# A change to a kernel

A Trainium2 kernel in Tile. Each change is traced through the code before it is run; then its result is given, and at the end why.

## The inputs

From the reference program:

~~~python
D_MODEL = 2048
BATCH = 1
SEQ = 256
DEPTH = 1
DEC_BATCH = 1
DEC_SEQ = 32
PAST_LEN = 128
CHUNK = 64
Q_BLOCK = 128
N_MEM = 256
EPS = 1e-6
NEG_INF = -1e30
GLA_HEADS = 4
GLA_DK = 128
GLA_DV = 256
GLA_GATE_RANK = 16
GLA_GATE_NORM = 16.0
DIFF_HEADS = 4
DIFF_DH = 64
DIFF_DV = 128
MEM_HEADS = 4
MEM_DH = 128
REL_BUCKETS = 32
REL_MAX_DIST = 128
D_FF = 5504
GLA_QK = GLA_HEADS * GLA_DK
GLA_V = GLA_HEADS * GLA_DV
DIFF_QK = DIFF_HEADS * 2 * DIFF_DH
DIFF_V = DIFF_HEADS * DIFF_DV
MEM_W = MEM_HEADS * MEM_DH
MIX_WIDTH = GLA_V + DIFF_V + MEM_W
SPLITS = (GLA_QK, GLA_QK, GLA_V, GLA_V, GLA_GATE_RANK, DIFF_QK, DIFF_QK, DIFF_V, MEM_W)
IN_WIDTH = GLA_QK * 2 + GLA_V * 2 + GLA_GATE_RANK + DIFF_QK * 2 + DIFF_V + MEM_W
kernel_name = 'hybrid_gla_diffattn_memory_macaron_step'
_first_inputs = setup_inputs
_narrow_inputs = setup_inputs
~~~

The reference program's inputs, by name, type and shape:

~~~text
x_prompt: float32 [1, 256, 2048]
x_sample: float32 [1, 32, 2048]
mem_prompt: float32 [1, 256, 2048]
cache_diff_k: float32 [1, 1, 128, 4, 128]
cache_diff_v: float32 [1, 1, 128, 4, 128]
state_gla: float32 [1, 1, 4, 128, 256]
cache_mem_k: float32 [1, 1, 256, 4, 128]
cache_mem_v: float32 [1, 1, 256, 4, 128]
rel_bias_table: float32 [32, 4]
norm_ffn1: float32 [1, 2048]
w_ffn1_in: float32 [1, 2048, 11008]
w_ffn1_out: float32 [1, 5504, 2048]
norm_mix: float32 [1, 2048]
w_in: float32 [1, 2048, 5136]
w_gla_g2: float32 [1, 16, 512]
b_gla_g: float32 [1, 512]
gla_out_norm: float32 [1, 256]
diff_q_norm: float32 [1, 64]
diff_k_norm: float32 [1, 64]
diff_lambda: float32 [1, 4, 64]
diff_out_norm: float32 [1, 128]
mem_norm: float32 [1, 2048]
w_mem_kv: float32 [1, 2048, 1024]
mem_q_norm: float32 [1, 128]
mem_k_norm: float32 [1, 128]
w_o: float32 [1, 2048, 2048]
norm_ffn2: float32 [1, 2048]
w_ffn2_in: float32 [1, 2048, 11008]
w_ffn2_out: float32 [1, 5504, 2048]
norm_final: float32 [1, 2048]
~~~

## The kernel

This version passes the check below. Parts that the changes do not touch are left out, as marked.

~~~python
import math
from collections import deque
from contextlib import ExitStack
import concourse.bass as bass
import concourse.tile as tile
from concourse import mybir
from concourse.masks import make_identity
from concourse._compat import with_exitstack
F32 = mybir.dt.float32
F32R = mybir.dt.float32r
I32 = mybir.dt.int32
AF = mybir.ActivationFunctionType
ALU = mybir.AluOpType
AX = mybir.AxisListType
PSUM = bass.MemoryType.PSUM
DRAM = bass.MemoryType.DRAM
P = 128
NT = 288
D = 2048
# ... lines 20 to 24 left out
TT = ((0, 128), (128, 128), (256, 32))
ACT_SET = "natural_log_exp_and_others"
C_GQ, C_GK, C_GV, C_GR, C_GLR, C_DQ, C_DK, C_DV, C_MQ = 0, 512, 1024, 2048, 3072, 3088, 3600, 4112, 4624
# ... lines 28 to 39 left out
):
    nc = tc.nc
    pe, dve, act, sp = nc.tensor, nc.vector, nc.scalar, nc.sync
    def pool(name, bufs=1, **kw):
        return ctx.enter_context(tc.tile_pool(name=name, bufs=bufs, **kw))
    const = pool("const")
    wsp = pool("wsp", 5)
# ... lines 47 to 52 left out
    ps2 = pool("ps2", 1, space=PSUM)
    dram = pool("dram", 1, space=DRAM)
    def c4(name):
        return c4p.tile([P, 1024], F32, tag="c4", name=name)
    def s1(name):
        return ps1.tile([P, 512], F32, tag="s1", name=name)
    def s2(name):
        return ps2.tile([P, 2, 512], F32, tag="s2", name=name)
    def sm(name):
        return smp.tile([P, 32], F32, tag="sm", name=name)
    def sq2(name):
        return sqp.tile([P, 2, NT], F32, tag="sq", name=name)
    def mm(out, lhsT, rhs, start=True, stop=True):
        pe.matmul(out, lhsT, rhs, start=start, stop=stop)
    def tr(out, in_):
        k = in_.shape[0]
        pe.transpose(out, in_, ident[:k, :k])
    def tt(out, a, b, op):
        dve.tensor_tensor(out, a, b, op=op)
    def mul(out, a, b):
        dve.tensor_tensor(out, a, b, op=ALU.mult)
    def ts(out, a, s):
        dve.tensor_scalar(out, a, s, None, op0=ALU.mult)
    def stt(out, a, s, b, op0, op1):
        dve.scalar_tensor_tensor(out, a, s, b, op0=op0, op1=op1)
    def split(hi, lo, src):
        act.copy(hi, src)
        tt(lo, src, hi.bitcast(F32), ALU.subtract)
    def gscale(out, src, g):
        act.activation(out, src, AF.Copy, scale=g)
    def gsplit(hi, lo, src, g):
        gscale(hi, src, g)
        stt(lo, src, g, hi.bitcast(F32), ALU.mult, ALU.subtract)
# ... lines 86 to 88 left out
    def add_group(w, r0, nks, cols, nc_):
        for nk in nks:
            chunks.append((w, r0, nk, cols, nc_))
# ... lines 92 to 95 left out
    def add_ffn(wi, wo):
        F = NF * P
        for a, b in HALVES:
            f = a
            while f < b:
                if f + 1 < b:
                    add_group(wi, 0, [4] * 4, [f * P], 256)
                    add_group(wi, 0, [4] * 4, [F + f * P], 256)
                    f += 2
                else:
                    add_group(wi, 0, [4] * 4, [f * P, F + f * P], 128)
# ... lines 107 to 114 stand in the diff
    add_ffn(w_ffn1_in[0], w_ffn1_out[0])
    for kind, c0, g in MIX:
        if kind == "glr":
            add_group(w_in[0], 0, [16], [c0], 16)
        else:
            add_group(w_in[0], 0, [4] * 4, [c0 + g * 256], 256)
# ... lines 121 to 125 left out
    nxt = [0, 0, 0]
    def load_chunk(i):
        w, r0, nk, cols, nc_ = chunks[i]
        t = wsp.tile([P, 1024], F32, tag="ws", name=f"ws{i}")
        n = nc_ * len(cols)
        v = t[:, :nk * n].rearrange("p (k c) -> p k c", c=n)
        for j, c0 in enumerate(cols):
            sp.dma_start(v[:, :, j * nc_:(j + 1) * nc_],
                         w[r0:r0 + nk * P, c0:c0 + nc_].rearrange("(k p) c -> p k c", p=P))
# ... lines 135 to 143 left out
    def loads_to(i):
        while nxt[0] <= min(i, len(chunks) - 1):
            load_chunk(nxt[0])
            nxt[0] += 1
    def splits_to(i):
        while nxt[1] <= min(i, len(chunks) - 1):
            split_chunk(nxt[1])
            nxt[1] += 1
    def consume():
        i = nxt[2]
        nxt[2] += 1
# ... lines 155 to 157 left out
    class Thread:
        def __init__(self, lag):
            self.q, self.lag, self.ready = deque(), lag, 0
        def add(self, fn, mark=None, lag=None, delay=1):
            if not self.q:
                self.ready = max(self.ready, nxt[2] + delay)
            self.q.append((fn, mark, self.lag if lag is None else lag))
        def step(self):
            fn, mark, lag = self.q.popleft()
            fn()
# ... lines 168 to 191 stand in the diff
            t.step()
    def gemm(nchunk, xs, nblk=2):
        ps = psm.tile([P, 2, 512], F32, tag="m", name=f"m{nxt[2]}")
        k = 0
        for ci in range(nchunk):
            nk, (wh, wl) = consume()
            for part in range(2):
                for b in range(nblk):
                    cs = slice(b * P, (b + 1) * P)
                    o = ps[:, b, :NT]
                    for j in range(nk):
                        xh, xl = xs(k + j)
                        if part == 0:
                            mm(o, wh[:, j, cs], xh, ci == 0 and j == 0, False)
                            mm(o, wh[:, j, cs], xl, False, False)
                        else:
                            mm(o, wl[:, j, cs], xh, False, ci == nchunk - 1 and j == nk - 1)
            k += nk
            if ci < nchunk - 1:
                side()
        return ps
    fstack = [None]
    def open_ffn():
        st = ExitStack()
        fstack[0] = (st, st.enter_context(tc.tile_pool(name=f"h{nxt[2]}", bufs=1)),
                     st.enter_context(tc.tile_pool(name=f"ft{nxt[2]}", bufs=1)))
# ... lines 218 to 222 left out
    sp.dma_start(gmem, mem_norm.rearrange("o (r c) -> (o r) c", c=P))
    mems = []
    for j, n in enumerate((1, 3, 4, 4)):
        t = c4(f"mem{j}").rearrange("p (m c) -> p m c", c=512)
        src = mem_prompt[0, :, j * 512:(j + 1) * 512].rearrange("(m p) c -> p m c", p=P)
        if j == 0:
            sp.dma_start(t[:, :, :256], src[:, :, :256])
            loads_to(0)
            sp.dma_start(t[:, :, 256:], src[:, :, 256:])
        else:
# ... lines 233 to 238 stand in the diff
    exp_tables()
    ident = const.tile([P, P], F32, name="ident")
    make_identity(nc, ident)
    ones = const.tile([P, P], F32, name="ones")
    dve.memset(ones, 1.0)
    x_res = const.tile([P, KB, NT], F32, name="x_res")
    uh = const.tile([P, KB, NT], F32R, name="uh")
    ul = const.tile([P, KB, NT], F32R, name="ul")
    acc = const.tile([P, 2, NT], F32, name="acc")
    G = const.tile([P, G_N], F32, name="G")
    dkc = const.tile([P, 4, P], F32, name="dkc")
    dvc = const.tile([P, 512], F32, name="dvc")
    Bx = const.tile([P, 4, 384], F32, name="Bx")
    Bs = const.tile([P, 160], F32, name="Bs")
    lam = const.tile([P, 1], F32, name="lam")
    mkn = ft.tile([P, P], F32, name="mkn")
# ... lines 255 to 260 left out
    def rsq(out, src, n, rows=P, scale=1.0):
        w = src.shape[1]
        v, r, t = (sm(f"rs{k}")[:rows, :w] for k in range(3))
        dve.tensor_scalar(v, src, 1.0 / n, EPS, op0=ALU.mult, op1=ALU.add)
        act.activation(r, v, AF.Ln)
        act.activation(r, r, AF.Exp, scale=-0.5)
        mul(t, v, r)
        stt(t, t, -0.5 * scale, r, ALU.mult, ALU.mult)
        stt(out, t, 1.5 * scale, r, ALU.add, ALU.mult)
    T3 = (0, 128, 160)
    def tok_sums(ps, blocks):
        for t, t0 in enumerate(T3):
            for j, b in enumerate(blocks):
                mm(ps[:, t:t + 1], b[:, t0:t0 + P], ones[:, 0:1], j == 0, j == len(blocks) - 1)
    def diags(r, d):
        d = d.rearrange("p (t c) -> p t c", c=P)
        for t in range(3):
            ts(d[:, t, :], ident, r[:, t:t + 1])
        return d
    def tok_spread(ps, diag):
        for t, t0 in enumerate(T3):
            mm(ps[:, t0:t0 + P], ones, diag[:, t, :])
    fresh = [True]
    def prep_sq(i):
        if fresh[0]:
            act.activation(acc, x_res[:, 2 * i:2 * i + 2, :], AF.Square)
            fresh[0] = False
        else:
            sq = sq2("sq")
            act.activation(sq, x_res[:, 2 * i:2 * i + 2, :], AF.Square)
            tt(acc, acc, sq, ALU.add)
# ... lines 292 to 295 left out
    def later_R(name, tables=True):
        st = {}
        def a():
            if tables:
                exp_tables()
            ps = s1(f"ss_{name}")
            tok_sums(ps, [acc[:, 0, :], acc[:, 1, :]])
            st["r"] = sm(f"r_{name}")
            rsq(st["r"][:, 0:3], ps[:, 0:3], float(D))
            fresh[0] = True
            st["dg"] = diags(st["r"], sq2("dg").rearrange("p a c -> p (a c)")[:, :384])
        def b():
            ps = s1(f"sp_{name}")
            tok_spread(ps, st["dg"])
            R = const.tile([P, NT], F32, tag="R", name=f"R_{name}")
            act.copy(R, ps[:, :NT])
            Rt[0] = R
        t_main.add(a, delay=2)
        t_main.add(b, f"R_{name}")
    def Rb(n):
        return Rt[0].unsqueeze(1).to_broadcast([P, n, NT])
    hp = fstack[0][1]
    mTh = hp.tile([P, 22, NT], F32R, tag="hh", name="mTh").rearrange("p a t -> p (a t)")[:, :4096]
    mTl = hp.tile([P, 22, NT], F32R, tag="hl", name="mTl").rearrange("p a t -> p (a t)")[:, :4096]
    mTh = mTh.rearrange("p (k m) -> p k m", m=256)
    mTl = mTl.rearrange("p (k m) -> p k m", m=256)
    mss = sm("mss")
    mrs = sm("mrs")
    pt = s1("gT")
    tr(pt[:, :16], gmem)
    act.copy(G[:, :16], pt[:, :16])
    def mem_piece(i):
        j, q = divmod(i, 2)
        pv = s1(f"mt{i}").rearrange("p (k m) -> p k m", m=256)
# ... lines 330 to 333 left out
            kb = 2 * i + k
            gsplit(mTh[:, kb, :], mTl[:, kb, :], pv[:, k, :], gcol(G_MEM + kb))
    def mem_squares(j):
        for m in range(2):
            act.activation(mems[j][:, m, :], mems[j][:, m, :], AF.Square, accum_out=mss[:, 4 * m + j:4 * m + j + 1])
    def gains_a():
# ... lines 340 to 352 stand in the diff
        for b in range(2):
            for t, (t0, n) in enumerate(TT):
                c = (2 * o + b) * P
                tr(ps[:, b, t0:t0 + n], xtiles[half, t][:n, c:c + P])
        act.copy(x_res[:, 2 * i:2 * i + 2, :], ps[:, :, :NT])
        prep_u(i, G_F1)
        prep_sq(i)
    mkT_p, mv_p = {}, {}
    def mem_group(g):
        ps = psm.tile([P, 2, 512], F32, tag="m", name=f"mm{g}")
        if g == 0:
            mem_piece(0)
            splits_to(0)
            mem_piece(1)
            splits_to(1)
        for ci in range(8):
            nk, (wh, wl) = consume()
            for part in range(2):
                for m in range(2):
                    ms = slice(m * P, (m + 1) * P)
                    for j in range(nk):
                        k = 2 * ci + j
                        if part == 0:
                            mm(ps[:, m, :], mTh[:, k, ms], wh[:, j, :], k == 0, False)
                            mm(ps[:, m, :], mTl[:, k, ms], wh[:, j, :], False, False)
                        else:
                            mm(ps[:, m, :], mTh[:, k, ms], wl[:, j, :], False, k == 15)
            if g == 0:
                if ci < 6:
# ... lines 382 to 391 stand in the diff
            if ci < 7:
                side()
# ... lines 394 to 407 stand in the diff
        dve.reduce_sum(ks[:, 0:8], s.rearrange("p m (h d) -> p (m h) d", d=P), axis=AX.X)
        rsq(ks[:, 8:16], ks[:, 0:8], 128.0)
    def km_b():
        for j in range(8):
            stt(km8[:, j, :], km8[:, j, :], ks[:, 8 + j:9 + j], mkn, ALU.mult, ALU.mult)
        sp.dma_start(mem_k_prompt[0, 0].rearrange("(m p) h d -> p m (h d)", p=P), km)
    def km_c():
        mkT_p[0] = c4("mkT_p").rearrange("p (h m) -> p h m", m=256)
        for g in range(2):
            pv = s1(f"mkt{g}").rearrange("p (h m) -> p h m", m=256)
            for h in range(2):
# ... lines 419 to 435 stand in the diff
    def lam_a():
        ld = S["ld"] = sq2("ld").rearrange("p a c -> p (a c)")[:, :256]
        sp.dma_start(ld, diff_lambda[0].rearrange("a d -> (a d)").unsqueeze(0).partition_broadcast(P))
        sp.dma_start(gdk, diff_k_norm.partition_broadcast(P))
        sp.dma_start(mats, c_mats[:, 128:672])
    def lam_b():
        l4 = S.pop("ld").rearrange("p (a b d) -> p a b d", a=2, b=2)
        pr = sq2("pr").rearrange("p a c -> p (a c)")[:, :128].rearrange("p (a d) -> p a d", d=64)
        mul(pr, l4[:, :, 0, :], l4[:, :, 1, :])
        lt = S["lt"] = sm("lt")
        dve.reduce_sum(lt[:, 0:2], pr, axis=AX.X)
        act.activation(lt[:, 2:4], lt[:, 0:2], AF.Exp)
        stt(lam, lt[:, 2:3], LAM0, lt[:, 3:4], ALU.add, ALU.subtract)
    def gains_b():
        a = S["grow"] = c4("grow")[:, :P]
        for r, n, src in ((G_MIX, 16, norm_mix), (G_F2, 16, norm_ffn2), (G_FIN, 16, norm_final), (G_BG, 4, b_gla_g),
                          (G_GO, 2, gla_out_norm), (G_DO, 1, diff_out_norm)):
            sp.dma_start(a[r - 33:r - 33 + n, :], src.rearrange("o (r c) -> (o r) c", c=P))
        for c in range(2):
            sp.dma_start(a[G_DQ - 33:G_DQ - 32, c * 64:(c + 1) * 64], diff_q_norm)
    def gains_c():
        pt = s1("gT")
# ... lines 458 to 460 left out
        ts(gcol(G_DO), gcol(G_DO), 1.0 - LAM0)
    def mks_a():
        S["mks"] = view("mks")
        sp.dma_start(S["mks"], cache_mem_k[0, 0].rearrange("(m p) h d -> p m (h d)", p=P))
        S["mv_s"] = view("mv_s")
        sp.dma_start(S["mv_s"], cache_mem_v[0, 0].rearrange("(m p) h d -> p m (h d)", p=P))
    def mks_b(g):
        if g == 0:
            S["mkT_s"] = c4("mkT_s").rearrange("p (h m) -> p h m", m=256)
        pv = s1(f"mks{g}").rearrange("p (h m) -> p h m", m=256)
# ... lines 471 to 474 left out
    def dks_a():
        S["dks"] = c4("dks")
        sp.dma_start(S["dks"][:, :512], cache_diff_k[0, 0].rearrange("p h d -> p (h d)"))
        sp.dma_start(dvc, cache_diff_v[0, 0].rearrange("p h d -> p (h d)"))
    def dks_b():
        pt_ = s1("dkst")
        for h in range(4):
            tr(pt_[:, h * P:(h + 1) * P], S["dks"][:, h * P:(h + 1) * P])
        gscale(dkc.rearrange("p h k -> p (h k)"), pt_, gcol(G_DQ))
    bias_d = dram.tile([4, 384], F32, name="bias_d")
    def bias_a():
        a = S["oh"] = c4("oh")
        sp.dma_start(a[:32, :384], c_onehot)
        sp.dma_start(a[:32, 384:388], rel_bias_table)
        sp.dma_start(a[:, 800:928], c_mats[:, 0:128])
    def bias_b():
        a = S["oh"]
        ps = s1("brow")
# ... lines 493 to 496 left out
    def bias_d_():
        a = S["hank"] = c4("hank").rearrange("p (h c) -> p h c", c=256)
        sp.dma_start(a, bass.AP(bias_d.tensor, bias_d.offset, [[1, P], [384, 4], [1, 256]]))
    def bias_e(g):
        pv = s1(f"bt{g}").rearrange("p (h c) -> p h c", c=256)
        for h in range(2):
            mm(pv[:, h, :], S["oh"][:, 800:928], S["hank"][:, 2 * g + h, :])
        act.copy(Bx[:, 2 * g:2 * g + 2, 128:384], pv)
    def bias_f():
        for h in range(4):
            sp.dma_start(Bs[32 * h:32 * h + 32, :], Bx[0:32, h, 128:288])
    def bias_g():
        dve.memset(Bx[0:64, :, 320:384], NEG)
        dve.tensor_copy(Bx[:, :, 0:128], Bx[:, :, 256:384])
    def wg2_a():
        S["wg2"] = c4("wg2")[:16, :512]
        sp.dma_start(S["wg2"], w_gla_g2[0])
    def s0_a():
        a = S["s0"] = c4("s0_s").rearrange("p (h e) -> p h e", e=256)
        sp.dma_start(a, state_gla[0, 0].rearrange("h d e -> d h e"))
    for f in (lam_a, lam_b, gains_b, gains_c, mks_a, lambda: mks_b(0), lambda: mks_b(1), dks_a, dks_b, bias_a, bias_b, bias_c, bias_d_,
              lambda: bias_e(0), lambda: bias_e(1), bias_f, bias_g):
        t_mem.add(f, lag=4)
    t_mem.add(wg2_a)
    t_mem.add(s0_a, "prep")
    def ffn(tag, mark, g_next, final=False):
        hp, fp = fstack[0][1], fstack[0][2]
        def ft(nm, bufs):
            return fp.tile([P, 2, NT], F32, tag=nm, bufs=bufs, name=f"{nm}_{tag}")
        def u(k):
            return uh[:, k, :], ul[:, k, :]
        for half, (a, b) in enumerate(HALVES):
            hh = hp.tile([P, 22, NT], F32R, tag="hh", name=f"hh{tag}{half}")
            hl = hp.tile([P, 22, NT], F32R, tag="hl", name=f"hl{tag}{half}")
            f = a
            while f < b:
# ... lines 533 to 535 left out
                need(mark)
                gs = ft("gs", 1)[:, :n]
                sg = ft("sg", 2)[:, :n]
                mul(gs, ps[:, :n, :NT], Rb(n))
                act.activation(gs, gs, AF.Silu)
                mul(sg, gs, Rb(n))
                if pair:
                    side()
                    ps = gemm(4, u)
                    up = ps[:, :2, :NT]
                else:
                    up = ps[:, 1:2, :NT]
                hm = ft("hm", 1)[:, :n]
                mul(hm, up, sg)
                split(hh[:, f - a:f - a + n, :], hl[:, f - a:f - a + n, :], hm)
                f += n
                if f == NF:
                    exp_tables()
                side()
# ... lines 555 to 561 stand in the diff
                    else:
                        prep_u(g, g_next)
                        prep_sq(g)
                side()
    ffn("a", "R_ffn1", G_MIX)
    need("prep")
    close_ffn()
    mstack = ExitStack()
    t4p = mstack.enter_context(tc.tile_pool(name="t4p", bufs=8))
    mxp = mstack.enter_context(tc.tile_pool(name="mxp", bufs=1))
    tlp = mstack.enter_context(tc.tile_pool(name="tlp", bufs=2))
    ttp = mstack.enter_context(tc.tile_pool(name="ttp", bufs=3))
    def t4(name, dt=F32):
        return t4p.tile([P, 4, NT], dt, tag="t4", name=name)
    def tL(name):
        return tlp.tile([P, 768], F32, tag="tL", name=name)
    def tT(name):
        return ttp.tile([P, 512], F32, tag="tT", name=name)
    cdh = mxp.tile([P, 8, NT], F32R, name="cdh")
    cdl = mxp.tile([P, 8, NT], F32R, name="cdl")
    aTs = [mxp.tile([P, NT], F32, name=f"aT{i}") for i in range(2)]
# ... lines 583 to 586 left out
    glr = mxp.tile([16, NT], F32, name="glr")
    rsm = mxp.tile([P, 9], F32, name="rsm")
    rsd = mxp.tile([P, 18], F32, name="rsd")
    osum = mxp.tile([P, 18], F32, name="osum")
    M = {}
    MS = 128 ** -0.5
    def head_sums(thread, key, rhs, n, w, out, scale):
        st = {}
        def a(g):
            if g == 0:
                st["sq"] = {}
            sq = st["sq"][g] = sq2("hsq")
            act.activation(sq, M[key][:, 2 * g:2 * g + 2, :], AF.Square)
        def b():
            ps = s1(f"hs_{key}")
            for g in range(2):
                for j in range(2):
                    h = 2 * g + j
                    for t in range(2):
                        c = (t * 4 + h) * w
                        mm(ps[:, c:c + w], st["sq"][g][:, j, t * P:(t + 1) * P], rhs)
                    mm(ps[32 * h:32 * h + 32, 8 * w:9 * w], st["sq"][g][:, j, 256:288], rhs)
# ... lines 609 to 625 stand in the diff
        ps = s2("msc")
# ... lines 627 to 639 stand in the diff
        pt_ = s1("mpT")[:, :256 * n]
        pv = pt_.rearrange("p (b q) -> p b q", b=2)
        for mb in range(2):
            for b in range(n):
                tr(pv[:, mb, b * P:(b + 1) * P], st["p"][:, b, mb * P:(mb + 1) * P])
        pT = tT("mpTs")[:, :256 * n]
        act.copy(pT, pt_)
        st["pT"] = pT.rearrange("p (b q) -> p b q", b=2)
    def mem_c(i):
        pT = M.pop(("mem", i))["pT"]
        ps = s1("mo")
        if i < 4:
            for mb in range(2):
                mm(ps[:, :256], mv_p[:, mb, i * P:(i + 1) * P], pT[:, mb, :], mb == 0, mb == 1)
# ... lines 654 to 661 left out
    def dk_a(t):
        t0, n = TT[t]
        st = M["dkt", t] = {}
        ps = st["ps"] = s1("dkt")
        for h in range(4):
            tr(ps[:n, h * P:(h + 1) * P], M["dk"][:, h, t0:t0 + n])
        sq = tT("dkq")
        act.activation(sq[:n, :], ps[:n, :], AF.Square)
        s = sm("dks")
        dve.reduce_sum(s[:n, 0:8], sq[:n, :].rearrange("p (g d) -> p g d", d=64), axis=AX.X)
        rsq(s[:n, 8:16], s[:n, 0:8], 64.0, rows=n)
        o = st["o"] = tT("dko")
# ... lines 674 to 676 left out
    def dk_b(t):
        t0, n = TT[t]
        o = M.pop(("dkt", t))["o"]
        dst = diff_k_prompt[0, 0, t0:t0 + n] if t < 2 else diff_k_sample[0, 0]
        sp.dma_start(dst.rearrange("p h d -> p (h d)"), o[:n, :])
        pv = s1("dkb").rearrange("p (h k) -> p h k", k=P)
        for h in range(4):
            tr(pv[:, h, :n], o[:n, h * P:(h + 1) * P])
        gscale(M["dk"][:, :, t0:t0 + n], pv[:, :, :n], gcol(G_DQ))
    def dv_a(t):
        t0, n = TT[t]
        if t == 0:
            M["dvt"] = mxp.tile([P, 3, 512], F32, tag="tk", name="dvt")
        ps = s1("dvt")
        for h in range(4):
            tr(ps[:n, h * P:(h + 1) * P], M["dv"][:, h, t0:t0 + n])
        act.copy(M["dvt"][:n, t, :], ps[:n, :])
# ... lines 694 to 745 stand in the diff
        pt_ = s1("daT")
        aT = tT("daTs")
        if i < 4:
            for j in range(3):
                tr(pt_[:, j * P:(j + 1) * P], a[:, j * P:(j + 1) * P])
            act.copy(aT[:, :384], pt_[:, :384])
# ... lines 752 to 757 left out
    def diff_c(i):
        aT = M.pop(("diff", i))["aT"]
        dvt = M["dvt"]
        ps = s1("do").rearrange("p (t d) -> p t d", d=P)
# ... lines 762 to 764 left out
        if i < 4:
            cs = slice(i * P, (i + 1) * P)
# ... lines 767 to 770 left out
        else:
            for h in range(4):
                cs = slice(h * P, (h + 1) * P)
                o = slice(32 * h, 32 * h + 32)
# ... lines 775 to 777 left out
        for t, j in enumerate(js):
            dve.tensor_copy(od[:, j, :], ps[:, t, :])
            act.activation(junk, od[:, j, :], AF.Square, accum_out=osum[:, j:j + 1])
    def od_a():
        od = M["od"]
        rsq(osum[:, 9:18], osum[:, 0:9], 128.0)
        mul(od, od, osum[:, 9:18].unsqueeze(2).to_broadcast([P, 9, P]))
    def od_b(g):
        od = M["od"]
        ps = s1("odt")
        if g < 2:
# ... lines 789 to 791 left out
            hs = slice(2 * g, 2 * g + 2)
# ... lines 793 to 797 left out
    def gla_z(hp_):
        if hp_ == 0:
            M["GB"] = t4("GB")
        ps = s2("gz")
# ... lines 802 to 811 left out
        act.activation(s, s, AF.Exp, scale=-1.0)
    def gla_g2():
        s, gb = M["S"], M["GB"]
        act.activation(s, s, AF.Ln, bias=1.0)
# ... lines 816 to 820 left out
        act.activation(gb, s, AF.Exp, scale=1.0 / 16.0)
# ... lines 822 to 825 left out
    def gla_k1(g):
        s = M["S"][:, 2 * g:2 * g + 2, :]
        e = M["E3", g] = sq2("E3")
        for h in range(2):
            b = s[:, h, 0:256].rearrange("p (c t) -> p c t", t=64)
            tt(e[:, h, 0:256].rearrange("p (c t) -> p c t", t=64),
               b[:, :, 63:64].to_broadcast([P, 4, 64]), b, ALU.subtract)
        tt(e[:, :, 256:288], s[:, :, 287:288].to_broadcast([P, 2, 32]), s[:, :, 256:288], ALU.subtract)
        act.activation(e, e, AF.Exp, scale=1.0 / 16.0)
        act.activation(s, s, AF.Exp, scale=-1.0 / 16.0)
    def gla_k2(g):
        s, k = M["S"][:, 2 * g:2 * g + 2, :], M["gk"][:, 2 * g:2 * g + 2, :]
        mul(s, s, k)
        mul(k, k, M.pop(("E3", g)))
    def gla_kdt(t):
        t0, n = TT[t]
        if t == 0:
            M["kdt"] = mxp.tile([P, 3, 512], F32, tag="tk", name="kdt")
        ps = s1("kdt")
        for h in range(4):
            tr(ps[:n, h * P:(h + 1) * P], M["gk"][:, h, t0:t0 + n])
        act.copy(M["kdt"][:n, t, :], ps[:n, :])
    def gla_v(h):
        raw = M.pop(("gv", h))
        hs = slice(h * 256, (h + 1) * 256)
        ps = s1("gvt")
# ... lines 852 to 856 left out
        ps = s1("gvts")
# ... lines 858 to 860 left out
    def gla_A(h):
        ke, qe = M["S"], M["GB"]
        ps = s1("gA")
        for t, (t0, n) in enumerate(TT):
            mm(ps[:n, t0:t0 + n], ke[:, h, t0:t0 + n], qe[:, h, t0:t0 + n])
        aT = aTs[h % 2]
        for t in range(2):
            ts_ = slice(t * P, (t + 1) * P)
# ... lines 869 to 871 left out
        pe_ = s1("gKe")
        for c in (0, 2):
            mm(pe_[:, 128 * c:128 * c + 256], kdt[0:64, c // 2, h * P:(h + 1) * P],
               gvt[c // 2][0:64, h * 256:(h + 1) * 256])
        st = M["st", h] = c4("st").rearrange("p (c e) -> p c e", e=256)
        act.copy(st[:, 0, :], pe_[:, 0:256])
        act.copy(st[:, 2, :], pe_[:, 256:512])
# ... lines 879 to 889 stand in the diff
        stt(st[:, 3, :], st[:, 2, :], dec[:, h, 3:4], po[:, 256:512], ALU.mult, ALU.add)
        ss = M["ss", h] = tT("gss")
        stt(ss[:, :256], S["s0"][:, h, :], dec[:, h, 4:5], pS[:, :256], ALU.mult, ALU.add)
    def gla_C(h):
        st = M.pop(("st", h))
        aT, qe, gvt, s0 = aTs[h % 2], M["GB"], M["gvt"], S["s0"]
        sp.dma_start(gla_state_prompt[0, 0, h], st[:, 3, :])
        sp.dma_start(gla_state_sample[0, 0, h], M.pop(("ss", h))[:, :256])
        ps = s2("go")
        for b in range(2):
            vs = slice(h * 256 + b * P, h * 256 + (b + 1) * P)
            es = slice(b * P, (b + 1) * P)
# ... lines 902 to 911 left out
        dve.tensor_copy(O, ps[:, :, :NT])
        sq = M["gsq", h] = sq2("gsq")
        act.activation(sq, O, AF.Square)
    def gla_D(h):
        sq = M.pop(("gsq", h))
        ps = s1("gn")
        tok_sums(ps, [sq[:, 0, :], sq[:, 1, :]])
        O = M["O", h // 2][:, 2 * (h % 2):2 * (h % 2) + 2, :]
        mul(O, O, M["sgr"][h // 2][:, 2 * (h % 2):2 * (h % 2) + 2, :])
        r = sm("gr")
        rsq(r[:, 0:3], ps[:, 0:3], 256.0)
        M["gdg", h] = diags(r, tT("gdg")[:, :384])
    def gla_E(h):
        ps = s1("gsp")
# ... lines 926 to 928 left out
        for b in range(2):
            j = 2 * (h % 2) + b
            o = M["O", h // 2][:, j, :]
            stt(o, o, gcol(G_GO + b), ps[:, :NT], ALU.mult, ALU.mult)
        js = slice(2 * (h % 2), 2 * (h % 2) + 2)
# ... lines 934 to 938 left out
    for kind, c0, g in MIX:
        if kind == "glr":
            ps = psm.tile([P, 2, 512], F32, tag="m", name="mglr")
            nk, (wh, wl) = consume()
            for j in range(nk):
                o = ps[:16, 0, :NT]
                mm(o, wh[:, j, :], uh[:, j, :], j == 0, False)
                mm(o, wh[:, j, :], ul[:, j, :], False, False)
                mm(o, wl[:, j, :], uh[:, j, :], False, j == nk - 1)
            mul(glr, ps[:16, 0, :NT], Rt[0][:16, :])
            for f in (lambda: gla_z(0), lambda: gla_z(1), gla_g1, gla_g2):
# ... lines 950 to 958 stand in the diff
        need("R_mix")
        pv = ps[:, :, :NT]
        if kind in ("mq", "dq", "dk", "dv", "gk"):
            if g == 0:
                M[kind] = t4(kind)
# ... lines 964 to 988 stand in the diff
                t_diff.add(lambda k=k: od_b(k), "diff" if k == 2 else None, lag=1)
        elif kind == "gq":
            need("E1")
            raw = sq2("gqraw")
            mul(raw, pv, Rb(2))
            qe = M["GB"][:, 2 * g:2 * g + 2, :]
            stt(qe, raw, 128 ** -0.5, qe, ALU.mult, ALU.mult)
        elif kind == "gv":
            if g == 0:
                need("mem")
                need("diff")
                M["gvt"] = [c4(f"gvt{t}") for t in range(3)]
                for t in range(3):
                    t_gla.add(lambda t=t: gla_kdt(t), lag=1)
            raw = M["gv", g] = sq2("gvraw")
            mul(raw, pv, Rb(2))
            t_gla.add(lambda g=g: gla_v(g), lag=1)
            def f1(g=g):
                gla_A(g)
# ... lines 1008 to 1016 stand in the diff
            if g == 3:
                t_gla.add(lambda: gla_D(3), delay=2)
                t_gla.add(lambda: gla_E(3), "gla")
        side()
    for half in range(2):
        if half == 1:
            need("gla")
        for g in range(8):
            if half == 0:
# ... lines 1026 to 1028 left out
            xs = x_res[:, 2 * g:2 * g + 2, :]
            tt(xs, xs, ps[:, :, :NT], ALU.add)
            if half == 1:
                prep_u(g, G_F2)
                prep_sq(g)
            side()
# ... lines 1035 to 1037 left out
    Y = {}
    last_sq = []
    def final_pair(g):
        if not Y:
            for t in range(3):
                for hf in range(2):
# ... lines 1044 to 1053 stand in the diff
            prep_sq(g)
        hf, c0 = divmod(g * 256, 1024)
        def f():
            ps = s1("yt")
            for t in range(2):
                for b in range(2):
                    tr(ps[:, t * 256 + b * P:t * 256 + (b + 1) * P], xg[:, b, t * P:(t + 1) * P])
            for t in range(2):
                act.copy(Y[t, hf][:, c0:c0 + 256], ps[:, t * 256:(t + 1) * 256])
            ps = s1("yts")
            for b in range(2):
                tr(ps[:, b * P:(b + 1) * P], xg[:, b, 160:288])
            act.copy(Y[2, hf][96:128, c0:c0 + 256], ps[96:128, :256])
        t_main.add(f, f"y{g}", delay=2)
        if g == 6:
            def f7():
                ps = s1("yss0")
                tok_sums(ps, [acc[:, 0, :], acc[:, 1, :]])
                act.copy(yr[:, 4:7], ps[:, 0:3])
            t_main.add(f7)
# ... lines 1074 to 1081 stand in the diff
        rows = slice(0, P) if t < 2 else slice(96, P)
        y = Y[t, hf][rows, :]
        if k % 2 == 0:
            ts(y, y, yr[rows, t:t + 1])
        else:
            gscale(y, y, yr[rows, t:t + 1])
        dst = y_prompt[0, t * P:(t + 1) * P] if t < 2 else y_sample[0]
        sp.dma_start(dst[:, hf * 1024:(hf + 1) * 1024], y)
    close_ffn()
_INS = ['x_prompt', 'x_sample', 'mem_prompt', 'cache_diff_k', 'cache_diff_v', 'state_gla', 'cache_mem_k',
        'cache_mem_v', 'rel_bias_table', 'norm_ffn1', 'w_ffn1_in', 'w_ffn1_out', 'norm_mix', 'w_in', 'w_gla_g2',
        'b_gla_g', 'gla_out_norm', 'diff_q_norm', 'diff_k_norm', 'diff_lambda', 'diff_out_norm', 'mem_norm',
        'w_mem_kv', 'mem_q_norm', 'mem_k_norm', 'w_o', 'norm_ffn2', 'w_ffn2_in', 'w_ffn2_out', 'norm_final']
# ... lines 1095 to 1117 left out
def kernel(**inputs):
# ... lines 1119 to 1126 left out
    for name, a in given + list(zip(("c_mats", "c_onehot"), _consts())):
        arrays[f"in_{name}_dram"] = a
        args.append(nc.dram_tensor(f"in_{name}_dram", a.shape, _mybir.dt.from_np(a.dtype), kind="ExternalInput").ap())
    for i, shape in enumerate(_OUTS):
        args.append(nc.dram_tensor(f"out_{i}_dram", shape, _mybir.dt.float32, kind="ExternalOutput").ap())
# ... lines 1132 to 1136 left out
~~~

## The check

Each version is built for the chip and then run in the instruction-level simulator with its race detector on. The run must end, and the outputs must be finite and agree with the reference within bounds. A version can fail by a data race, a semaphore race, a deadlock, NaN or inf, wrong values, a read of memory that it has not written, or a refusal by the build. The simulator fills memory that was never written with NaN and refuses most reads of bytes that still belong to an earlier tile. Tile gives a tile its slot at its first write; tiles of one tag take their slots in the order in which the code first writes them, while other ready work may be reordered; a deadlock over slots is found when the kernel is built.

## Change 1, to the kernel above

~~~diff
--- before.py
+++ after.py
@@ -107,8 +107,8 @@
                     f += 1
             for g in range(8):
                 add_group(wo, a * P, kparts(b - a), [g * 256], 256)
-    MIX = [(k, c, g) for k, c, n in (("dq", C_DQ, 2), ("dk", C_DK, 2), ("dv", C_DV, 2), ("mq", C_MQ, 2),
-                                     ("gk", C_GK, 2), ("glr", C_GLR, 1), ("gr", C_GR, 4), ("gq", C_GQ, 2),
+    MIX = [(k, c, g) for k, c, n in (("gr", C_GR, 4), ("mq", C_MQ, 2), ("dq", C_DQ, 2), ("dk", C_DK, 2),
+                                     ("dv", C_DV, 2), ("glr", C_GLR, 1), ("gk", C_GK, 2), ("gq", C_GQ, 2),
                                      ("gv", C_GV, 4)) for g in range(n)]
     for g in range(2):
         add_group(w_mem_kv[0], 0, [2] * 8, [g * 512], 512)
@@ -168,24 +168,22 @@
             self.ready = nxt[2] + lag
             if mark:
                 done.add(mark)
-        def pipe(self, stages, n, mark=None, order=None, lag=None):
-            last = n + len(stages) - 2
-            for s in range(last + 1):
-                def f(s=s):
-                    for k in order or reversed(range(len(stages))):
-                        if 0 <= s - k < n:
-                            stages[k](s - k)
-                self.add(f, mark if s == last else None, lag=lag)
+        def pipe(self, steps, n, mark=None, lags=None):
+            rounds = n + max(age for st in steps for _, age in st)
+            for r in range(rounds):
+                for k, st in enumerate(steps):
+                    todo = [(fn, r - age) for fn, age in st if 0 <= r - age < n]
+                    if todo:
+                        self.add(lambda todo=todo: [fn(i) for fn, i in todo], lag=lags[k] if lags else None)
+            if mark:
+                self.add(lambda: None, mark)
     done = set()
     t_main, t_mem, t_diff, t_gla = threads = [Thread(1), Thread(2), Thread(2), Thread(2)]
-    turn = [0]
-    def side():
-        for k in range(len(threads)):
-            t = threads[(turn[0] + k) % len(threads)]
-            if t.q and t.ready <= nxt[2]:
-                turn[0] = (turn[0] + k + 1) % len(threads)
+    def side(most=2):
+        for t in threads:
+            if most and t.q and t.ready <= nxt[2]:
                 t.step()
-                return
+                most -= 1
     def need(mark):
         while mark not in done:
             t = next(t for t in threads if any(x[1] == mark for x in t.q))
@@ -233,6 +231,15 @@
             sp.dma_start(t, src)
         mems.append(t)
         loads_to(n)
+    xtiles = {}
+    def load_x(half, t):
+        t0, n = TT[t]
+        a = c4(f"x{half}{t}")
+        src = x_prompt[0, t0:t0 + n] if t < 2 else x_sample[0]
+        sp.dma_start(a[:n, :], src[:, half * 1024:(half + 1) * 1024])
+        xtiles[half, t] = a
+    load_x(0, 0)
+    load_x(0, 1)
     garow = ft.tile([17, P], F32, name="garow")
     sp.dma_start(garow[0:16, :], norm_ffn1.rearrange("o (r c) -> (o r) c", c=P))
     sp.dma_start(garow[16:17, :], mem_q_norm)
@@ -340,13 +347,6 @@
         pt = s1("gT")
         tr(pt[:, :17], garow)
         act.copy(G[:, 16:33], pt[:, :17])
-    xtiles = {}
-    def load_x(half, t):
-        t0, n = TT[t]
-        a = c4(f"x{half}{t}")
-        src = x_prompt[0, t0:t0 + n] if t < 2 else x_sample[0]
-        sp.dma_start(a[:n, :], src[:, half * 1024:(half + 1) * 1024])
-        xtiles[half, t] = a
     def x_step(i):
         half, o = divmod(i, 4)
         ps = s2(f"xt{i}")
@@ -382,10 +382,10 @@
                     mem_piece(ci + 2)
                 if ci % 2 == 0:
                     mem_squares(ci // 2)
-                for c, h, t in ((0, 0, 0), (0, 0, 1), (0, 0, 2), (2, 1, 0), (4, 1, 1), (6, 1, 2)):
+                for c, h, t in ((0, 0, 2), (2, 1, 0), (4, 1, 1), (6, 1, 2)):
                     if c == ci:
                         load_x(h, t)
-                if ci == 2:
+                if ci == 5:
                     t_main.add(gains_a)
                     for i in range(8):
                         t_main.add(lambda i=i: x_step(i), f"x{i}")
@@ -394,14 +394,16 @@
         return ps
     def view(name):
         return c4(name).rearrange("p (m c) -> p m c", c=512)
-    ps = mem_group(0)
-    dve.reduce_sum(mrs[:, 0:2], mss[:, 0:8].rearrange("p (m j) -> p m j", j=4), axis=AX.X)
-    rsq(mrs[:, 2:4], mrs[:, 0:2], float(D))
+    psk = mem_group(0)
     km = ft.tile([P, 2, 512], F32, tag="km", name="km")
     ks = sm("ks")
-    for m in range(2):
-        ts(km[:, m, :], ps[:, m, :], mrs[:, 2 + m:3 + m])
     km8 = km.rearrange("p m (h d) -> p (m h) d", d=P)
+    def km_0():
+        sp.dma_start(mkn, mem_k_norm.partition_broadcast(P))
+        dve.reduce_sum(mrs[:, 0:2], mss[:, 0:8].rearrange("p (m j) -> p m j", j=4), axis=AX.X)
+        rsq(mrs[:, 2:4], mrs[:, 0:2], float(D))
+        for m in range(2):
+            ts(km[:, m, :], psk[:, m, :], mrs[:, 2 + m:3 + m])
     def km_a():
         s = ft.tile([P, 2, 512], F32, tag="kq", name="kq")
         act.activation(s, km, AF.Square)
@@ -419,17 +421,19 @@
                 for m in range(2):
                     tr(pv[:, h, m * P:(m + 1) * P], km8[:, 4 * m + 2 * g + h, :])
             gscale(mkT_p[0][:, 2 * g:2 * g + 2, :], pv, gcol(G_MQ))
-    t_mem.add(km_a)
-    t_mem.add(km_b)
-    t_mem.add(km_c)
     side()
-    sp.dma_start(mkn, mem_k_norm.partition_broadcast(P))
-    ps = mem_group(1)
+    psv = mem_group(1)
     mv_p = view("mv_p")
-    for m in range(2):
-        ts(mv_p[:, m, :], ps[:, m, :], mrs[:, 2 + m:3 + m])
-    t_mem.add(lambda: sp.dma_start(mem_v_prompt[0, 0].rearrange("(m p) h d -> p m (h d)", p=P), mv_p))
+    def mv_0():
+        for m in range(2):
+            ts(mv_p[:, m, :], psv[:, m, :], mrs[:, 2 + m:3 + m])
+    def mv_1():
+        sp.dma_start(mem_v_prompt[0, 0].rearrange("(m p) h d -> p m (h d)", p=P), mv_p)
     need("x7")
+    km_0()
+    mv_0()
+    for f in (km_a, km_b, km_c, mv_1):
+        t_mem.add(f)
     later_R("ffn1", tables=False)
     side()
     S = {}
@@ -555,7 +559,14 @@
             for g in range(8):
                 ps = gemm(len(kparts(b - a)), lambda k: (hh[:, k, :], hl[:, k, :]))
                 xs = x_res[:, 2 * g:2 * g + 2, :]
-                stt(xs, ps[:, :, :NT], 0.5, xs, ALU.mult, ALU.add)
+                if final and half == 1 and g == 7:
+                    sq = sq2("sql")
+                    last_sq.append(sq)
+                    for j in range(2):
+                        stt(xs[:, j, :], ps[:, j, :NT], 0.5, xs[:, j, :], ALU.mult, ALU.add)
+                        act.activation(sq[:, j, :], xs[:, j, :], AF.Square)
+                else:
+                    stt(xs, ps[:, :, :NT], 0.5, xs, ALU.mult, ALU.add)
                 if half == 1:
                     if final:
                         final_pair(g)
@@ -609,17 +620,6 @@
             rsq(out, ps[:, 0:9 * w], n, scale=scale)
         thread.add(lambda: (a(0), a(1)))
         thread.add(b)
-    def mem_softmax(sv, p, rs):
-        n = sv.shape[1]
-        m = sm("mx")
-        dve.reduce_max(m[:, 0:n], sv, axis=AX.X)
-        stt(m[:, 2:2 + n], m[:, 0:n], -1.0, rs, ALU.mult, ALU.mult)
-        for q in range(n):
-            act.activation(p[:, q, :], sv[:, q, :], AF.Exp, bias=m[:, 2 + q:3 + q], scale=rs[:, q:q + 1],
-                           accum_out=m[:, 4 + q:5 + q])
-        dve.reciprocal(m[:, 6:6 + n], m[:, 4:4 + n])
-        for q in range(n):
-            ts(p[:, q, :], p[:, q, :], m[:, 6 + q:7 + q])
     def mem_a(i):
         st = M["mem", i] = {}
         q = M["mq"]
@@ -627,13 +627,29 @@
         if i < 4:
             for b in range(2):
                 mm(ps[:, b, :256], q[:, i, b * P:(b + 1) * P], mkT_p[0][:, i, :])
-            p = st["p"] = tT("mp")[:, :512].rearrange("p (a m) -> p a m", m=256)
-            mem_softmax(ps[:, :, :256], p, rsm[:, 0:8].rearrange("p (t h) -> p t h", h=4)[:, :, i])
+            st["s"], st["rs"] = ps[:, :, :256], rsm[:, 0:8].rearrange("p (t h) -> p t h", h=4)[:, :, i]
         else:
             for h in range(4):
                 mm(ps[32 * h:32 * h + 32, 0, :256], q[:, h, 256:288], S["mkT_s"][:, h, :])
-            p = st["p"] = tT("mps")[:, :256].rearrange("p (a m) -> p a m", m=256)
-            mem_softmax(ps[:, 0:1, :256], p, rsm[:, 8:9])
+            st["s"], st["rs"] = ps[:, 0:1, :256], rsm[:, 8:9]
+    def mem_e(i):
+        st = M["mem", i]
+        sv, rs = st["s"], st["rs"]
+        n = sv.shape[1]
+        p = st["p"] = tT("mp")[:, :256 * n].rearrange("p (a m) -> p a m", m=256)
+        m = st["m"] = sm("mx")
+        dve.reduce_max(m[:, 0:n], sv, axis=AX.X)
+        stt(m[:, 2:2 + n], m[:, 0:n], -1.0, rs, ALU.mult, ALU.mult)
+        for q in range(n):
+            act.activation(p[:, q, :], sv[:, q, :], AF.Exp, bias=m[:, 2 + q:3 + q], scale=rs[:, q:q + 1],
+                           accum_out=m[:, 4 + q:5 + q])
+    def mem_n(i):
+        st = M["mem", i]
+        m, p = st["m"], st["p"]
+        n = p.shape[1]
+        dve.reciprocal(m[:, 6:6 + n], m[:, 4:4 + n])
+        for q in range(n):
+            ts(p[:, q, :], p[:, q, :], m[:, 6 + q:7 + q])
     def mem_b(i):
         st = M["mem", i]
         n = 2 if i < 4 else 1
@@ -694,52 +710,54 @@
     def dv_out():
         sp.dma_start(diff_v_prompt[0, 0].rearrange("(t p) h d -> p t (h d)", p=P), M["dvt"][:, 0:2, :])
         sp.dma_start(diff_v_sample[0, 0].rearrange("p h d -> p (h d)"), M["dvt"][:32, 2, :])
-    def diff_softmax(L, ps, bias, rs, segs):
-        m = sm("dm")
+    SEG_P, SEG_S = ((0, 128), (128, 384)), ((0, 160),)
+    def diff_a(i):
+        st = M["diff", i] = {}
+        q, k = M["dq"], M["dk"]
+        ps = st["s"] = s2("dsc")
+        for c in range(2):
+            r = slice(64 * c, 64 * c + 64)
+            if i < 4:
+                mm(ps[:, c, 0:128], q[r, i, 0:128], k[r, i, 0:128])
+                mm(ps[:, c, 128:384], q[r, i, 128:256], k[r, i, 0:256])
+                continue
+            for h in range(4):
+                o = slice(32 * h, 32 * h + 32)
+                mm(ps[o, c, 0:128], q[r, h, 256:288], dkc[r, h, :])
+                mm(ps[o, c, 128:160], q[r, h, 256:288], k[r, h, 256:288])
+    def diff_s(i):
+        st = M["diff", i]
+        ps = st["s"]
+        L = st["L"] = tL("dL")[:, :768 if i < 4 else 320].rearrange("p (c k) -> p c k", c=2)
+        m = st["m"] = sm("dm")
+        segs = SEG_P if i < 4 else SEG_S
+        bias = Bx[:, i, :] if i < 4 else Bs
         ns = len(segs)
         mv = m[:, 0:2 * ns].rearrange("p (c s) -> p c s", s=ns)
         for j, (c0, c1) in enumerate(segs):
             for c in range(2):
-                stt(L[:, c, c0:c1], ps[:, c, c0:c1], rs[c][j], bias[:, c0:c1], ALU.mult, ALU.add)
+                k = j * 8 + i * 2 + c if i < 4 else 16 + c
+                stt(L[:, c, c0:c1], ps[:, c, c0:c1], rsd[:, k:k + 1], bias[:, c0:c1], ALU.mult, ALU.add)
             dve.reduce_max(mv[:, :, j:j + 1], L[:, :, c0:c1], axis=AX.X)
         ts(m[:, 4:4 + 2 * ns], m[:, 0:2 * ns], -1.0)
+    def diff_e(i):
+        st = M["diff", i]
+        L, m, segs = st["L"], st["m"], SEG_P if i < 4 else SEG_S
+        ns = len(segs)
         for j, (c0, c1) in enumerate(segs):
             for c in range(2):
                 k = c * ns + j
                 act.activation(L[:, c, c0:c1], L[:, c, c0:c1], AF.Exp, bias=m[:, 4 + k:5 + k],
                                accum_out=m[:, 8 + k:9 + k])
-        return m
-    def diff_mix(L, m, segs):
+    def diff_n(i):
+        st = M["diff", i]
+        L, m, segs = st["L"], st["m"], SEG_P if i < 4 else SEG_S
         ns = len(segs)
         dve.reciprocal(m[:, 12:12 + 2 * ns], m[:, 8:8 + 2 * ns])
         ts(m[:, 12 + ns:12 + 2 * ns], m[:, 12 + ns:12 + 2 * ns], lam[:, 0:1])
         for j, (c0, c1) in enumerate(segs):
             ts(L[:, 1, c0:c1], L[:, 1, c0:c1], m[:, 12 + ns + j:13 + ns + j])
             stt(L[:, 0, c0:c1], L[:, 0, c0:c1], m[:, 12 + j:13 + j], L[:, 1, c0:c1], ALU.mult, ALU.subtract)
-    SEG_P, SEG_S = ((0, 128), (128, 384)), ((0, 160),)
-    def diff_a(i):
-        st = M["diff", i] = {}
-        q, k = M["dq"], M["dk"]
-        ps = s2("dsc")
-        if i < 4:
-            for c in range(2):
-                r = slice(64 * c, 64 * c + 64)
-                mm(ps[:, c, 0:128], q[r, i, 0:128], k[r, i, 0:128])
-                mm(ps[:, c, 128:384], q[r, i, 128:256], k[r, i, 0:256])
-            L = st["L"] = tL("dL").rearrange("p (c k) -> p c k", c=2)
-            rs = [[rsd[:, t * 8 + i * 2 + c:t * 8 + i * 2 + c + 1] for t in range(2)] for c in range(2)]
-            st["m"] = diff_softmax(L, ps, Bx[:, i, :], rs, SEG_P)
-        else:
-            for c in range(2):
-                r = slice(64 * c, 64 * c + 64)
-                for h in range(4):
-                    o = slice(32 * h, 32 * h + 32)
-                    mm(ps[o, c, 0:128], q[r, h, 256:288], dkc[r, h, :])
-                    mm(ps[o, c, 128:160], q[r, h, 256:288], k[r, h, 256:288])
-            L = st["L"] = tL("dLs")[:, :320].rearrange("p (c k) -> p c k", c=2)
-            rs = [[rsd[:, 16 + c:17 + c]] for c in range(2)]
-            st["m"] = diff_softmax(L, ps, Bs, rs, SEG_S)
-        diff_mix(L, st["m"], SEG_P if i < 4 else SEG_S)
     def diff_b(i):
         st = M["diff", i]
         a = st["L"][:, 0, :]
@@ -879,11 +897,11 @@
     def gla_B(h):
         st = M["st", h]
         kdt, gvt = M["kdt"], M["gvt"]
-        po = s1("gKo")
+        pb = s2("gKo")
+        po, pS = pb[:, 0, :], pb[:, 1, :]
         for c in (1, 3):
             mm(po[:, 128 * (c - 1):128 * (c - 1) + 256], kdt[64:128, c // 2, h * P:(h + 1) * P],
                gvt[c // 2][64:128, h * 256:(h + 1) * 256])
-        pS = s1("gKs")
         mm(pS[:, :256], kdt[0:32, 2, h * P:(h + 1) * P], gvt[2][0:32, h * 256:(h + 1) * 256])
         stt(st[:, 1, :], st[:, 0, :], dec[:, h, 1:2], po[:, 0:256], ALU.mult, ALU.add)
         stt(st[:, 2, :], st[:, 1, :], dec[:, h, 2:3], st[:, 2, :], ALU.mult, ALU.add)
@@ -950,9 +968,6 @@
                 t_gla.add(f)
             t_gla.add(gla_g3, "E1")
             t_gla.add(gla_g4)
-            for g in range(2):
-                t_gla.add(lambda g=g: gla_k1(g))
-                t_gla.add(lambda g=g: gla_k2(g))
             side()
             continue
         ps = gemm(4, u)
@@ -964,25 +979,28 @@
             mul(M[kind][:, 2 * g:2 * g + 2, :], pv, Rb(2))
         if kind == "gr":
             if g % 2 == 0:
-                if g == 2:
-                    need("mem")
                 M.setdefault("sgr", []).append(t4("sgr"))
             raw = M["sgr"][g // 2][:, 2 * (g % 2):2 * (g % 2) + 2, :]
             mul(raw, pv, Rb(2))
             act.activation(raw, raw, AF.Silu)
             if g == 3:
                 exp_tables()
+        elif kind == "gk" and g == 1:
+            for j in range(2):
+                t_gla.add(lambda j=j: gla_k1(j))
+                t_gla.add(lambda j=j: gla_k2(j), lag=1)
         elif kind == "mq" and g == 1:
             head_sums(t_mem, "mq", ones[:, 0:1], 128.0, 1, rsm, MS)
-            t_mem.pipe((mem_a, mem_b, mem_c), 5, "mem")
+            t_mem.pipe([[(mem_a, 0), (mem_c, 2), (mem_b, 1), (mem_e, 0)], [(mem_n, 0)]], 5, "mem", lags=(1, 2))
         elif kind == "dq" and g == 1:
             head_sums(t_diff, "dq", bcols, 64.0, 2, rsd, DS)
         elif kind == "dk" and g == 1:
-            t_diff.pipe((dk_a, dk_b), 3)
+            t_diff.pipe([[(dk_b, 1), (dk_a, 0)]], 3)
         elif kind == "dv" and g == 1:
             for t in range(3):
                 t_diff.add(lambda t=t: dv_a(t), lag=1)
-            t_diff.pipe((diff_a, diff_b, diff_c), 5, order=(0, 2, 1), lag=3)
+            t_diff.pipe([[(diff_a, 0), (diff_c, 2), (diff_b, 1), (diff_s, 0)], [(diff_e, 0)], [(diff_n, 0)]], 5,
+                        lags=(1, 1, 1))
             t_diff.add(dv_out, lag=1)
             t_diff.add(od_a)
             for k in range(3):
@@ -1008,9 +1026,9 @@
                 if g:
                     gla_D(g - 1)
             def f2(g=g):
-                gla_B(g)
                 if g:
                     gla_E(g - 1)
+                gla_B(g)
             t_gla.add(f1, lag=1)
             t_gla.add(f2, lag=1)
             t_gla.add(lambda g=g: gla_C(g), lag=1)
@@ -1044,10 +1062,6 @@
                     Y[t, hf] = c4(f"y{t}{hf}")
         xp = x_res[:, 2 * g:2 * g + 2, :]
         xg = fstack[0][2].tile([P, 2, NT], F32, tag="sg", bufs=2, name="xg")
-        if g == 7:
-            sq = sq2("sql")
-            act.activation(sq, xp, AF.Square)
-            last_sq.append(sq)
         for b in range(2):
             ts(xg[:, b, :], xp[:, b, :], gcol(G_FIN + 2 * g + b))
         if g < 7:
@@ -1074,8 +1088,11 @@
     yr = sm("yr")
     ffn("b", "R_ffn2", None, final=True)
     ps = s1("yss")
-    tok_sums(ps, [last_sq[0][:, 0, :], last_sq[0][:, 1, :]])
+    for j in range(2):
+        for t, t0 in enumerate(T3):
+            mm(ps[:, 4 * j + t:4 * j + t + 1], last_sq[0][:, j, t0:t0 + P], ones[:, 0:1])
     tt(yr[:, 8:11], ps[:, 0:3], yr[:, 4:7], ALU.add)
+    tt(yr[:, 8:11], ps[:, 4:7], yr[:, 8:11], ALU.add)
     rsq(yr[:, 0:3], yr[:, 8:11], float(D))
     need("y7")
     for k, (hf, t) in enumerate(((0, 0), (0, 1), (0, 2), (1, 2), (1, 0), (1, 1))):
~~~

### Trace

1. The hunks, in order.
 - MIX becomes gr, mq, dq, dk, dv, glr, gk, gq, gv.
 - `pipe` takes steps made of (function, age) pairs. `side` may step two threads, with t_main first.
 - `load_x` moves up, and x00 and x01 load before `garow` (tag c4).
 - The x steps are queued at `ci == 5`.
 - `psk` and `psv` (tag m) are held until after `need("x7")`; `km_0` and `mv_0` evacuate them.
 - The last FFN pair gets split adds and squares (`sql`, tag sq).
 - Memory softmax becomes `mem_e` and `mem_n`. Diff softmax becomes `diff_s`, `diff_e`, `diff_n` (tags s2, tL, tT, sm).
 - `gla_B` uses one s2 tile. `gla_k` is queued after gk, `need("mem")` leaves gr, and E runs before B in `f2`.
 - The final sums use columns 0:3 and 4:7 of `yss`.

2. Does the weight stream still match its use? `add_group` and the consuming loop both iterate the same `MIX`, and glr keeps its one 16-column chunk, so every `consume()` meets its own chunk.

3. The new `pipe`, for memory with n=5 and largest age 2, has 7 rounds.
 - Round 0: a(0), e(0); then n(0).
 - Round 2: a(2), c(0), b(1), e(2); then n(2).
 - Round 5: c(3), b(4). Round 6: c(4). An empty step is skipped, and the mark follows.
 - b(i) comes a round after n(i), and c(i) a round after b(i). `todo=todo` binds each list.
 - For dk there are 4 rounds; b(t-1) pops what a(t-1) stored. The order is sound.

4. Single s2 slot: can a score tile be held while another is wanted? `mem_a` writes "msc" and `mem_e` reads it in the same step; c and b between them use s1. `diff_a` and `diff_s` likewise share a step. `gla_B` writes and reads its tile in one function. No thread can take s2 between, since a step runs whole.

5. tT has 3 slots. Memory holds p(r) and pT(r-1) between steps, and c(r-2) comes before b(r-1), so it holds two. dk holds `dko` across a round, and `dk_b` frees it before `dk_a` takes `dkq`; `dkq` ends at its reduction, before `dko` is needed. The peak is 3. Diff holds one `daTs`, which c frees before the next b. In gla, E frees `gdg` before B takes `gss`. In code order no write needs a slot freed later.

6. tL has 2 slots: L(r) lives from `diff_s(r)` to `diff_b(r)` in the next round, and that b precedes `diff_s(r+1)`. One is live.

7. t4 has 8 slots, and gr no longer demands "mem". Does gk find a slot? Let U be the chunk count after dv. mq ends at U-24. Head sums run at U-23 and U-21; rounds start at U-19, U-16, U-13, U-10, U-7, then U-4, U-3; the mark follows at about U-2. t_mem stands ahead of t_diff and t_gla in `side`, and t_main is idle here. So the last mq read is issued in code before GB (about U+2) and gk (U+5).
 Live tiles then: sgr0, sgr1, dq, dk, dv, GB, with dv released by the three `dv_a` at U+1 to U+3. Adding gk and S (inferred as t4 from its indexing) gives 7. The od allocation is unprinted; its 9×128 size equals one t4 tile, which would make 8. It fits.

8. Tag "tk" has one slot, used by dvt and then kdt. `need("diff")` at gv g=0 precedes the queueing of `gla_kdt`, and `dv_out` precedes the "diff" mark in t_diff. kdt therefore follows every dvt read.

9. gk data: `gla_k1` and `gla_k2` are queued at gk g=1, after both `mul(M[kind]...)` writes and behind `gla_g4` in the same thread. The kdt transposes queue later still. Lines 816 to 825 of g3/g4 are left out and nothing is taken from them. `need("E1")` still guards GB for gq.

10. Holding `psk` through `mem_group(1)`: this needs two slots of tag m. The pool line is left out. A tile is two banks; s2 takes two of the eight. Between the groups the x steps use s2 and the `gT` transpose uses s1, not tag m; `km_0` and `mv_0` precede the first FFN `gemm`. With two m slots the order is valid. With one, the second group would need a slot freed only later in code. The printed lines do not settle the count.

11. Bytes before reads: `mkn` is loaded in `km_0`, before `km_b`. `mss` columns come from `mem_squares` at ci 0, 2, 4, 6, all before `km_0`. `ks` is first written in `km_a`. `mv_p` is written in `mv_0`, before `mv_1`. `km_*` and `mv_1` run before "prep", so before `close_ffn`.

12. c4 order at the start is mem0–3, x00, x01, x02, x10, x11, x12, unchanged. `gains_a`, queued at ci 5 with nxt 6, is ready at nxt 7, in the ci 6 `side`, after x12's load. mv_p now precedes mkT_p, both after all the x reads.

13. Diff indices: for i<4, `j*8+i*2+c` equals the old `t*8+i*2+c`; the sample keeps `16+c`. m spans at most 16 of 32 columns. The negated maxima sit at 4:, sums at 8:, reciprocals at 12:, as before.
 Each `stt` has a single PSUM tensor input, the limit the Trainium skill's PSUM page sets for VectorE.

14. sm: mx can live beside dks and three rsq tiles, five in all; `km_0` has mss, mrs and three, also five. The old `km_a` with mrs, ks and three needed five as well, if it ran during group 1. The pool count is left out.

15. sq: the mq and dq head sums do not overlap (ready by U-21 against U-15). E3 beside `gqraw` makes two, which `head_sums` already needs.

16. `yss`: six single matmuls, each with start, in one bank. Does a later start harm earlier columns? The PSUM page says `first_mm` clears bits, not data, and none of these accumulates. Each `tt` takes one PSUM input. `yr[:, 4:7]` comes from `f7`, queued at g=6 behind y6; the sides of g=7's gemm step it in code before the sum. `last_sq` is bound before `ffn("b")` is called.

17. `gla_B` banks: po at 0:256 and 256:512 of bank 0, pS in bank 1; all are single matmuls. E before B needs `gdg` and the gated O from f1.

18. Silu on gr now comes first; `exp_tables()` follows at g=3, before mq's exponentials. `need("R_mix")` precedes the multiply.

19. No fault was found. The riskiest new access is gk's first write without a `need("mem")`; the lags in `lags=(1, 2)` and the 24 chunks of dq, dk and dv close it in code order. The remaining doubt is the unprinted slot count of tag m, where a deadlock would be the failure. The forecast is a pass.

Verdict before the run: it passes the check (chance of passing: 84 in 100).

### Result

The version passed the check.

## Why change 1 passed

A near version deadlocked:

~~~text
DeadlockException: Deadlock detected!
Tile gk_10921 (needed by I-10922, InstTensorTensor from kernel.py::73) is waiting for a slot of tag 't4' of pool 't4p' (bufs=8); all of that tag's slots are held by GB_9586, S_9720, dk_9970, dq_9687, mq_10563, od_10812, sgr_9125, sgr_9372.
Tile ws344_10997 (needed by I-10998, InstDMACopy from kernel.py::133) is waiting for a slot of tag 'ws' of pool 'wsp' (bufs=5); all of that tag's slots are held by ws339_10736, ws340_10776, ws341_10835, ws342_10891, ws343_10930.
Tile dsc_10969 (needed by I-10970, InstMatmult from kernel.py::66) is waiting for a slot of tag 's2' of pool 'ps2' (bufs=1); all of that tag's slots are held by msc_10960.
[cut]
~~~

From that version to this one:

~~~diff
--- before.py
+++ after.py
@@ -108,6 +108,6 @@
             for g in range(8):
                 add_group(wo, a * P, kparts(b - a), [g * 256], 256)
-    MIX = [(k, c, g) for k, c, n in (("gr", C_GR, 4), ("glr", C_GLR, 1), ("dq", C_DQ, 2), ("dk", C_DK, 2),
-                                     ("dv", C_DV, 2), ("mq", C_MQ, 2), ("gk", C_GK, 2), ("gq", C_GQ, 2),
+    MIX = [(k, c, g) for k, c, n in (("gr", C_GR, 4), ("mq", C_MQ, 2), ("dq", C_DQ, 2), ("dk", C_DK, 2),
+                                     ("dv", C_DV, 2), ("glr", C_GLR, 1), ("gk", C_GK, 2), ("gq", C_GQ, 2),
                                      ("gv", C_GV, 4)) for g in range(n)]
     for g in range(2):
~~~

The tag to count is `t4` (8 slots) around the first write of the `gk` tile, now that the `gr` branch no longer calls `need("mem")`. In the passing order, 24 chunks of dq, dk and dv separate mq from the glr chunk. With U the count after dv, the last `mem_a` is stepped near U-7 and the last `dv_a` near U+3, while `gk` is first written near U+5. Live then are two sgr, dq, dk, GB and gk, which makes 6. S's first write is not printed, but the near version numbers it after dq, which is written there 4 chunks after glr as gk is here, so S follows gk. od joins only from `diff_c`, near U+10, which makes 8.

In the near version only `MIX` differs, and mq stands right before gk. Counting from mq's end, gk is written 4 chunks later and the first `mem_a` is due 5 later. od is already written. The message lists exactly GB, S, dk, dq, mq, od, sgr, sgr, and `msc_10960` is numbered after `gk_10921`. So in code order, every release of those eight comes after gk. The `dsc` wait behind `msc` is likely part of the cycle.

The rule comes from the check's statement of Tile and from the message: a first write needs a free slot of its tag. No program was produced, so nothing reaches a chip.

The trace in hindsight. Step 7 decided it, by counting the mq schedule against the first gk write; step 19 named that access as the riskiest. Its chunk counts recount correctly (mq ends at U-24, mark near U-2, gk at U+5). It took S and od as `t4` tiles by inference; the near version's message lists both under that tag. Its total of 8 with od holds, though S (by the near version's numbering) and od come after gk in code order. The pass settles step 10's doubt about tag `m` and step 14's about `sm`: the unprinted counts suffice. Step 16's claim about `f7` rests on the left-out `kparts`, and the pass agrees with it.

To carry over. When a reorder moves a producer next to another tile of the same tag, or drops a `need`, count the live tiles of that tag at the new first write and check that the last queued reader of a freed one is stepped earlier in code.
